# A change to a kernel

A Trainium2 kernel in raw Bass. Each change is traced through the code before it is run; then its result is given, and at the end why.

## The inputs

From the reference program:

~~~python
D_MODEL = 1024
BATCH = 1
SEQ = 1024
DEPTH = 1
DEC_BATCH = 8
DEC_SEQ = 1
PAST_LEN = 2048
PAGE_SIZE = 128
N_HEADS = 8
HEAD_DIM = 64
N_KV_HEADS = 2
GROUP = N_HEADS // N_KV_HEADS
ROT_DIM = HEAD_DIM // 4
ROPE_THETA = 500000.0
CMP_BLOCK = 32
CMP_STRIDE = 16
CMP_HIDDEN = 64
SEL_BLOCK = 64
N_SEL = 16
SEL_FORCE = 1.0e6
WINDOW = 512
Q_BLOCK = 128
D_RNN = D_MODEL
RNN_BLOCKS = 8
RNN_BW = D_RNN // RNN_BLOCKS
CONV_W = 4
RG_C = 8.0
N_EXPERTS = 64
TOP_K = 6
D_EXPERT = 256
D_SHARED = 256
ROUTED_SCALE = 2.5
MOE_BLOCK = 128
DN_ALPHA = (2.0 * DEPTH) ** 0.25
DN_BETA = (8.0 * DEPTH) ** -0.25
LN_EPS = 1e-5
Q_WIDTH = N_HEADS * HEAD_DIM
KV_WIDTH = 2 * N_KV_HEADS * HEAD_DIM
IN_SPLITS = (Q_WIDTH, KV_WIDTH, KV_WIDTH, KV_WIDTH, 3 * N_HEADS, D_RNN, D_RNN, D_MODEL, D_MODEL)
N_IN = sum(IN_SPLITS)
F32 = jnp.float32
kernel_name = 'hybrid_nsa_rglru_moe_deepnorm_step'
~~~

The reference program's inputs, by name, type and shape:

~~~text
x_prompt: float32 [1, 1024, 1024]
x_sample: float32 [8, 1, 1024]
cache_cmp_kv: float32 [1, 160, 128, 2, 2, 64]
cache_sel_kv: float32 [1, 160, 128, 2, 2, 64]
cache_win_kv: float32 [1, 8, 512, 2, 2, 64]
state_conv: float32 [1, 8, 3, 1024]
state_rnn: float32 [1, 8, 1024]
page_table: int32 [8, 16]
w_in: float32 [1, 1024, 5400]
conv_w: float32 [1, 4, 1024]
conv_b: float32 [1, 1024]
w_rg_a: float32 [1, 8, 128, 128]
b_rg_a: float32 [1, 1024]
w_rg_i: float32 [1, 8, 128, 128]
b_rg_i: float32 [1, 1024]
lru_lambda: float32 [1, 1024]
cmp_pos_k: float32 [1, 32, 64]
cmp_pos_v: float32 [1, 32, 64]
w_cmp_k1: float32 [1, 32, 64, 64]
w_cmp_k2: float32 [1, 64, 64]
w_cmp_v1: float32 [1, 32, 64, 64]
w_cmp_v2: float32 [1, 64, 64]
w_branch_attn: float32 [1, 512, 1024]
w_branch_rnn: float32 [1, 1024, 1024]
w_out: float32 [1, 1024, 1024]
ln1_g: float32 [1, 1024]
ln1_b: float32 [1, 1024]
w_router: float32 [1, 1024, 64]
router_bias: float32 [1, 64]
w_exp_gate: float32 [1, 64, 1024, 256]
w_exp_up: float32 [1, 64, 1024, 256]
w_exp_down: float32 [1, 64, 256, 1024]
w_sh_gate: float32 [1, 1024, 256]
w_sh_up: float32 [1, 1024, 256]
w_sh_down: float32 [1, 256, 1024]
ln2_g: float32 [1, 1024]
ln2_b: float32 [1, 1024]
~~~

## The kernel

This version passes the check below. Parts that the changes do not touch are left out, as marked.

~~~python
from contextlib import ExitStack
import numpy as np
import concourse.bass as bass
from concourse import mybir
F32 = mybir.dt.float32
I32 = mybir.dt.int32
U32 = mybir.dt.uint32
ALU = mybir.AluOpType
ACT = mybir.ActivationFunctionType
AX = mybir.AxisListType.X
P = 128
D = 1024
KT = D // P
SEQ = 1024
BD = 8
NTOK = SEQ + BD
NT = SEQ // P + 1
# ... lines 18 to 27 left out
C_G = C_U + D
C_A = C_G + D
C_B = C_A + D
CH = NTOK // 3
WINDOW = 512
NE = 64
TOPK = 6
# ... lines 35 to 41 stand in the diff
NEG = -1e30
ROUTED_SCALE = 2.5
def constants():
    p = np.arange(P, dtype=np.float64)[:, None]
    c = np.arange(P, dtype=np.float64)[None, :]
    parts = {}
    parts["ident"] = (p == c) * 1.0
# ... lines 49 to 71 left out
    where, at = {}, 0
# ... lines 73 to 82 left out
    def do(self, ins, sem=None):
        sem = self.chain if sem is None else sem
        ins.then_inc(sem, 1)
        self.count[sem.name] = self.count.get(sem.name, 0) + 1
        self.last = (sem, self.count[sem.name])
# ... lines 88 to 90 left out
    def step(self, ins, sem=None):
        self.do(ins, sem)
        self.settle()
# ... lines 94 to 101 left out
def attention_plan():
    units, per, qk, rel = [], {}, 0, 0
    G, lo = 0, 0
    for i in range(7, -1, -1):
        units.append(dict(i=i, kind="c", n=2, group=None, after=None))
        for j in range(4):
# ... lines 108 to 112 left out
            for p, (kind, c, t0, n) in enumerate(parts):
                u = dict(i=i, j=j, kind=kind, chunk=c, t0=t0, n=n, group=G, last=p == len(parts) - 1)
                if i >= 4:
                    u["after"] = per.get((G - 2, p))
# ... lines 117 to 130 left out
    at, n = [], 0
# ... lines 132 to 145 left out
def build(nc, a, o, x1_dram, y_dram):
    ctx = ExitStack()
    with ctx:
        arena = ctx.enter_context(nc.sbuf_tensor("arena", [P, 52736], F32))
        PS = ctx.enter_context(nc.psum_tensor("PS", [P, 8, 512], F32))
        names = {}
        def sem(name):
            if name not in names:
                names[name] = ctx.enter_context(nc.semaphore(name))
            return names[name]
        def isb(name, shape, dt=I32):
            return ctx.enter_context(nc.sbuf_tensor(name, shape, dt))
        def at(off, *shape):
            n = int(np.prod(shape))
            assert off + n <= 52736, (off, shape)
            v = arena[:, off:off + n]
            if len(shape) == 2:
                v = v.rearrange("p (a b) -> p a b", a=shape[0])
            elif len(shape) == 3:
                v = v.rearrange("p (a b c) -> p a b c", a=shape[0], b=shape[1])
            return v
# ... lines 167 to 170 left out
        ident = arena[:, 0:P]
# ... lines 172 to 258 left out
        RT = at(EB, KT, NTOK)
        mT = at(EB + 8256, KT, NTOK)
# ... lines 261 to 263 left out
        xc = at(E0 + 1060, NTOK)
        gg = at(E0 + 2092, 2, NTOK)
        rr, aa, th, ii, vv, hs = (at(E0 + 4156 + k * NTOK, NTOK) for k in range(6))
        orows = at(E0 + 11692, D)
# ... lines 268 to 273 left out
        sg = at(E0 + 8256, 2, NTOK)
        m1 = at(E0 + 8256 + 2064, NTOK)
        x1T = at(4000, KT, NTOK)
        x1tok = at(12256, NT, D)
        xr = at(21472, 2, D)
        lnw = at(25568, 4, D)
        st = at(29664, 2, 16)
        wout = at(42400, KT, D)
        assert E0 == 30784 and E0 + 8256 + 3 * NTOK <= 42400
# ... lines 283 to 285 left out
        wsd = at(48192, 2, D)
        shT = at(21472, 2, NTOK)
        sil = at(41088, NTOK)
# ... lines 289 to 312 left out
        wexd = at(38976, 2, 2, D)
        xg = at(43072, 2, D)
        xgT = at(45120, 2, KT, P)
        hsl = at(47168, 2, DE)
        hh_ = at(47680, 2, DE)
# ... lines 318 to 325 stand in the diff
        i8 = isb("i8", [P, 8], U32)
        dsti = isb("dsti", [P, 2, TOPK])
        rowb = isb("rowb", [P, 2, 8])
        slotall = isb("slotall", [P, P])
# ... lines 330 to 336 stand in the diff
        widx = rowb[:, 0, 0:2]
        wrow = at(29700, 2)
# ... lines 339 to 345 stand in the diff
        s_wtb = sem("wtb_in")
        cmpc_mm = sem("cmpc_mm")
        cmpc_ev = sem("cmpc_ev")
        x_turned = sem("x_turned")
        xT_ready = sem("xT_ready")
# ... lines 351 to 370 left out
        for name in ("gu_mm", "gu_free", "wex", "wexd", "xg", "xgT_mm", "xgT_ev", "yd", "ix", "pg"):
# ... lines 372 to 396 left out
        def rows_of(t):
            return P if t < NT - 1 else BD
        TAIL = [NT - 1] + list(range(NT - 1))
        ORDER = [NT - 1, NT - 2] + list(range(NT - 2))
        CT_AT = {j: 2 * (j - 2) for j in range(2, 6)}
        before = {n: 2 * NT + 3 * (2 + n // 2) + n + (1 if n % 2 == 0 else 3) for n in range(8)}
# ... lines 403 to 411 left out
        for b, (kind, _) in enumerate(stream):
# ... lines 413 to 418 left out
        def _(sp):
# ... lines 420 to 423 left out
            sp.dma_start(ident, a["consts"][:, 0:P]).then_inc(s_load[0], 16)
# ... lines 425 to 476 left out
            for k, nm in enumerate(("conv_b", "b_rg_a", "b_rg_i", "lru_lambda")):
                sp.dma_start(vrows[36 + k:37 + k], a[nm].rearrange("r (k c) -> r k c", c=P)).then_inc(sv, 16)
            sp.wait_ge(sem("dk2_used"), SEL_U + 1)
            for b, (kind, c0) in enumerate(stream):
# ... lines 481 to 499 left out
                if b == 2 * KT + RING + 2:
                    for m in met:
                        sp.wait_ge(m, 2)
                    sp.dma_start(wout, a["w_out"].rearrange("(k p) n -> p k n", p=P)).then_inc(s_load[1], 16)
            for m in met:
                sp.wait_ge(m, 3)
            def x_in(m):
                t = TAIL[m]
                n = rows_of(t)
# ... lines 509 to 512 left out
            for k, nm in enumerate(("ln1_g", "ln1_b", "ln2_g", "ln2_b")):
                sp.dma_start(lnw[:, k, :], a[nm].broadcast_to([P, D])).then_inc(sem("wrt_in"), 16)
            sp.dma_start(wrt, a["w_router"].rearrange("(k p) n -> p k n", p=P)).then_inc(sem("wrt_in"), 16)
            sp.dma_start(rb, a["router_bias"].broadcast_to([P, NE])).then_inc(sem("wrt_in"), 16)
            sp.dma_start(wsg, a["w_sh_gate"].rearrange("(k p) n -> p k n", p=P)).then_inc(s_load[3], 16)
            sp.dma_start(wsu, a["w_sh_up"].rearrange("(k p) n -> p k n", p=P)).then_inc(s_load[3], 16)
            for m, t in enumerate(TAIL):
                n = rows_of(t)
                if m + 2 < NT:
                    sp.wait_ge(sem("xr_used"), m + 1)
                    x_in(m + 2)
                sp.wait_ge(sem("x1_done"), m + 1)
                sp.dma_start(x1_dram[t * P:t * P + n, :], x1tok[0:n, t, :]).then_inc(sem("x1_out"), 16)
            sp.wait_ge(sem("mix_mm"), NT)
            sp.dma_start(wsd, a["w_sh_down"].rearrange("(k p) n -> p k n", p=P)).then_inc(s_load[2], 16)
            for s in range(2):
# ... lines 529 to 534 stand in the diff
            sp.wait_ge(sem("shT_done"), 2)
            for s in range(2):
                if s:
                    sp.wait_ge(sem("table_step"), 4)
                sp.dma_start(wexd[:, s, :, :].rearrange("p k n -> p (k n)"),
                             a["w_exp_down"][s].rearrange("(p k) n -> p (k n)", p=P)).then_inc(sem(f"wexd{s}"), 16)
# ... lines 541 to 547 stand in the diff
                sp.wait_ge(sem(f"gu_mm{s}"), i + 1)
                for w, name in ((wex[:, 0], "w_exp_gate"), (wex[:, 1], "w_exp_up")):
                    sp.dma_start(w[:, s, :, :].rearrange("p k n -> p (k n)"),
                                 a[name][bass.ds(x, 1), :, :].rearrange("u (p k) n -> (u p) (k n)", p=P)).then_inc(sem(f"wex{s}"), 16)
            def down_in(i, s, x):
                sp.wait_ge(sem("y_mm"), i * 2 + s + 1)
                sp.dma_start(wexd[:, s, :, :].rearrange("p k n -> p (k n)"),
                             a["w_exp_down"][bass.ds(x, 1), :, :].rearrange("u (p k) n -> (u p) (k n)", p=P)).then_inc(sem(f"wexd{s}"), 16)
            def spare_in(i, s):
                x = sp.value_load(blke[0:1, bass.ds(i * 2 + s, 1)], min_val=0, max_val=NE - 1)
                gate_up_in(i, s, x)
                down_in(i, s, x)
            with sp.Fori(1, NE // 2) as i:
                experts = [sp.value_load(blke[0:1, bass.ds(i * 2 + s, 1)], min_val=0, max_val=NE - 1) for s in range(2)]
                for s, x in enumerate(experts):
                    gate_up_in(i, s, x)
                for s, x in enumerate(experts):
                    down_in(i, s, x)
            for lo, hi in SPARE:
                with sp.If(blocks > 2 * lo):
                    with sp.Fori(lo, hi) as i:
                        with sp.If(i * 2 < blocks):
                            spare_in(i, 0)
                            with sp.If(i * 2 + 1 < blocks):
                                spare_in(i, 1)
# ... lines 573 to 581 stand in the diff
                dst = o["y_p"][t * P:(t + 1) * P, :] if n == P else o["y_s"]
                sp.dma_start(dst, x1tok[0:n, t, :]).then_inc(sem("y_out"), 16)
            sp.wait_ge(sem("y_out"), 16 * NT)
            sp.wait_ge(out_done, 12 * 16)
        @block.tensor
        def _(pe):
            E = Engine(pe, sem("pe_chain"), met[0], met[1:])
            mm = nc.tensor.matmul
            def turn(out, in_, n):
                return nc.tensor.transpose(out, in_, ident[0:n, 0:n])
# ... lines 592 to 597 left out
            def turn_x(t):
                n = rows_of(t)
                pe.wait_ge(s_x[t % 4], 16 * (t // 4 + 1))
                for hf in range(2):
                    bank = next_bank()
                    for k in range(4):
                        ins = turn(PS[:, bank, k * P:k * P + n], xin[0:n, t % 4, (hf * 4 + k) * P:(hf * 4 + k + 1) * P], n)
                    E.do(ins, x_turned)
                    turned_into.append([(xT_ready, 2 * t + hf + 1)])
            def turn_tile(m, groups):
                t = ORDER[m]
                n = rows_of(t)
                for g3 in groups:
                    if g3 == 0:
                        pe.wait_ge(tok_ev, m + 1)
                    elif g3 == 1:
# ... lines 614 to 617 left out
                    for k in range(4):
                        if g3 < 2:
                            src = (qtok, qrtok)[g3][0:n, m % 2, k * P:(k + 1) * P]
                        elif k < 2:
# ... lines 622 to 627 left out
            def project_cmp(t, k):
                return mm(PS[:, t % 4, 0:KV + 24], xT[:, k, t * P:(t + 1) * P], wta[:, k, :], start=k == 0, stop=k == KT - 1)
            def project_sample():
                strips = [(0, 0, wtb, 0, 256), (1, 0, wtb, 256, 512), (2, 0, wtb, 512, 896), (3, 0, wtb, 896, 1024), (3, 128, wta, 0, 280)]
                for k in range(KT):
                    for q, at_, w, c0, c1 in strips:
                        ins = mm(PS[32 * q:32 * q + BD, 5, at_:at_ + c1 - c0], xT[:, k, SEQ:NTOK], w[:, k, c0:c1], start=k == 0 and at_ == 0, stop=k == KT - 1, skip_group_check=True)
# ... lines 635 to 645 left out
            def cmp_hidden():
                pe.wait_ge(sem("ct_a"), 8)
                pe.wait_ge(sem("ct_d"), 8)
                for kv in range(2):
                    for p in range(8):
                        ins = mm(PS[:, 4, kv * 132:(kv + 1) * 132], W1[:, kv, p, :],
# ... lines 652 to 660 left out
            pe.wait_ge(s_load[0], 16)
# ... lines 662 to 910 left out
            for m in range(0, SEL_U + 2, 2):
# ... lines 912 to 914 left out
                if m >= 2:
# ... lines 916 to 921 left out
                    if s == GROUP:
                        pe.wait_ge(sem("dp_ready"), 2)
                        E.do(mm(PS[0:64, 4, 0:127], const("group", 64), Pc[0:64, :], start=True, stop=True), sem("ds_done"))
# ... lines 925 to 959 left out
            pe.wait_ge(sem("held"), 2)
# ... lines 961 to 1015 left out
            pe.wait_ge(s_load[1], 16)
# ... lines 1017 to 1064 left out
            pe.wait_ge(s_load[3], 32)
# ... lines 1066 to 1074 left out
            def per_tile(bank, lhs):
                M2 = Mm.rearrange("p t e -> p (t e)")
                mm(PS[:, bank, :], lhs, M2[:, 0:512], start=True, stop=True)
                E.do(mm(PS[:, bank + 1, 0:NE], lhs, M2[:, 512:576], start=True, stop=True), sem("table_mm"))
# ... lines 1079 to 1095 left out
            per_tile(6, const("before"))
# ... lines 1097 to 1110 left out
            pe.wait_ge(s_load[2], 16)
# ... lines 1112 to 1123 left out
            def turn_rows(i, s, first):
                pe.wait_ge(sem(f"xg{s}"), 16 * i + 16)
                for hf in range(2):
                    if not (first and s == 0):
                        pe.wait_ge(sem(f"xgT_ev{hf}"), 2 * i + s)
                    for k in range(4):
                        ins = turn(PS[:, hf, k * P:(k + 1) * P], xg[:, s, hf * 4 + k::8], P)
                    ins.then_inc(sem(f"xgT_mm{hf}"), 1)
            def gate_up(s, k0, k1):
                for k in range(k0, k1):
                    ins = mm(PS[:, 2 + s, :].rearrange("p (h n) -> p h n", h=2), xgT[:, s, k, :], wex[:, :, s, k, :], start=k == 0, stop=k == KT - 1)
# ... lines 1135 to 1140 left out
            def down(s, c):
                for k in range(2):
                    ins = mm(PS[:, 4 + 2 * s + c, :], hT[:, s, k, :], wexd[:, s, k, c * 512:(c + 1) * 512], start=k == 0, stop=k == 1)
                return ins
            blocks = pe.value_load(nblk[0:1, 0:1], min_val=NE, max_val=NBLK)
# ... lines 1146 to 1149 left out
                    pe.wait_ge(sem("xgT_ev0"), 2 * i + s + 1)
# ... lines 1151 to 1169 left out
            def spare(i, s):
                for hf in range(2):
                    pe.wait_ge(sem(f"xgT_ev{hf}"), 2 * i + 2 + s)
# ... lines 1173 to 1181 left out
                down(s, 1).then_inc(sem("y_mm"), 1)
                turn_rows(i + 1, s, False)
            for lo, hi in SPARE:
                with pe.If(blocks > 2 * lo):
                    with pe.Fori(lo, hi) as i:
                        with pe.If(i * 2 < blocks):
# ... lines 1188 to 1193 stand in the diff
            fn = nc.scalar.activation
            def copy(out, in_):
                return fn(out, in_, ACT.Copy)
            turned_from = [0]
            def take_bank():
                turned_from[0] += 1
                return 6 + (turned_from[0] - 1) % 2
            def x_T(t):
                n = rows_of(t)
                for hf in range(2):
                    act.wait_ge(x_turned, 2 * t + hf + 1)
                    E.do(copy(xT[:, hf * 4:hf * 4 + 4, t * P:t * P + n],
                              PS[:, take_bank(), :].rearrange("p (k c) -> p k c", k=4)[:, :, 0:n]), xT_ready)
            def tok_T(m, groups):
                t = ORDER[m]
                n = rows_of(t)
                for g3 in groups:
                    act.wait_ge(tok_turned, E.count.get(tokT_ready.name, 0) + 1)
                    k = 4 if g3 < 2 else 2
                    E.do(fn((qT, qrT, kvT)[g3][:, :, t * P:t * P + n],
                            PS[:, take_bank(), :].rearrange("p (k c) -> p k c", k=4)[:, 0:k, 0:n], ACT.Copy,
                            scale=SCALE if g3 < 2 else 1.0), tokT_ready)
# ... lines 1216 to 1222 left out
            def q_out(m):
                return qtok[0:rows_of(ORDER[m]), m % 2, :].rearrange("p (j g d) -> p g j d", j=4, g=2)
            x_T(0)
            for t in range(NT - 1):
# ... lines 1227 to 1229 left out
                E.do(fn(gate[:, t, :], PS[:, t % 4, KV:KV + 24], ACT.Sigmoid), cmpc_ev)
# ... lines 1231 to 1236 left out
            E.do(fn(gate[0:BD, NT - 1, :], PS[96:96 + BD, 5, 384:408], ACT.Sigmoid), tok_ev)
            for j in range(NT - 1):
# ... lines 1239 to 1250 left out
                if j == 6:
                    act.wait_ge(sem("hid_add"), 1)
                    for kv in range(2):
                        E.do(fn(gh[0:64, 2 * kv:2 * kv + 2, :], hidp[0:64, 2 * kv:2 * kv + 2, 0:63], ACT.Gelu_apprx_tanh, bias=cbias[0:64, kv:kv + 1]), cmp_ev if kv else None)
# ... lines 1255 to 1262 left out
            def exps(k):
# ... lines 1264 to 1275 left out
                for g in range(2):
                    E.do(fn(probs(u)[:, g, :, :], PS[:, b + g, 0:u["n"] * P].rearrange("p (t c) -> p t c", c=P), ACT.Exp,
                            bias=negm[:, h, kd, u["chunk"], g:g + 1], accum_out=sums[:, h, kd, u["chunk"], g:g + 1]), exp_done if g else None)
# ... lines 1279 to 1298 left out
            def softmax_exp(n, slot):
                act.wait_ge(sem("dmx_done"), slot + 1)
                E.step(fn(SS[0:64, 0:n], SS[0:64, 0:n], ACT.Exp, bias=sm[0:64, slot, 1:2], accum_out=sm[0:64, slot, 2:3]), sem("dexp_done"))
# ... lines 1302 to 1319 left out
            def gelu(b):
# ... lines 1321 to 1323 left out
                for kv in range(2):
                    E.do(fn(ghs[0:64, 2 * kv:2 * kv + 2, :], hid[0:64, 2 * kv:2 * kv + 2, :], ACT.Gelu_apprx_tanh, bias=cbias[0:64, kv:kv + 1]), sem("dg_done") if kv else None)
# ... lines 1326 to 1380 left out
            E.do(fn(SS[0:64, 1024:2049], SS[0:64, 1024:2049], ACT.Exp, bias=sm[0:64, 2, 1:2], accum_out=sm[0:64, 2, 3:4]), sem("dexp_done"))
# ... lines 1382 to 1388 left out
            E.do(fn(lam[:, 1, :], lam[:, 0, :], ACT.Exp, scale=-1.0), sem("vec_ev"))
# ... lines 1390 to 1394 left out
            for n in range(KT):
# ... lines 1396 to 1404 left out
                E.do(fn(gg[:, n % 2, :].rearrange("p (a b) -> p a b", a=3), PS[:, 3:6, 0:CH], ACT.Gelu_apprx_tanh), sem("g_ev"))
# ... lines 1406 to 1408 left out
                E.step(fn(rr.rearrange("p (a b) -> p a b", a=3), PS[:, 0:3, 0:CH], ACT.Sigmoid, bias=vec[:, n, 37:38]), sem("r_ev"))
                act.wait_ge(sem("i_mm"), n + 1)
                E.do(fn(ii.rearrange("p (a b) -> p a b", a=3), PS[:, 3:6, 0:CH], ACT.Sigmoid, bias=vec[:, n, 38:39]), sem("i_ev"))
                E.do(fn(aa, rr, ACT.Exp, scale=lam[:, 3, n:n + 1]))
                E.do(fn(th, rr, ACT.Tanh, scale=lam[:, 4, n:n + 1]), sem("a_done"))
                act.wait_ge(sem("v_done"), n + 1)
                E.do(fn(vv, vv, ACT.Sqrt), sem("sq_done"))
# ... lines 1416 to 1421 left out
            for n in range(KT):
                for h in range(2):
# ... lines 1424 to 1426 left out
                    E.do(fn(sg[:, h, :].rearrange("p (a b) -> p a b", a=3), PS[:, 0:3, 0:CH], ACT.Sigmoid), sem("sg_done"))
            E.meet()
            def x1_T(m):
                t = TAIL[m]
                n = rows_of(t)
                for hf in range(2):
                    gi = 2 * m + hf
                    act.wait_ge(sem("x1_T"), gi + 1)
                    E.do(copy(x1T[:, hf * 4:hf * 4 + 4, t * P:t * P + n],
                              PS[:, 4 + gi % 2, :].rearrange("p (k c) -> p k c", k=4)[:, :, 0:n]), sem("x1T_ev"))
            def scores(m):
                t = TAIL[m]
                n = rows_of(t)
                act.wait_ge(sem("lg_mm"), m + 1)
                E.do(fn(sc[0:n, t, :], PS[0:n, 6 + m % 2, 0:NE], ACT.Sigmoid), sem("lg_ev"))
            act.wait_ge(sem("mix_mm"), 1)
            for q in range(4):
                E.do(copy(x1tok[0:BD, NT - 1, q * 256:(q + 1) * 256], PS[32 * q:32 * q + BD, 0, 0:256]), sem("mix_ev") if q == 3 else None)
            for m in range(NT):
                n = rows_of(TAIL[m])
                act.wait_ge(sem("var_done"), m + 1)
                E.do(fn(st[0:n, m % 2, 14:15], st[0:n, m % 2, 13:14], ACT.Sqrt), sem("std_done"))
# ... lines 1449 to 1455 left out
            for hb in range(2):
# ... lines 1457 to 1459 left out
                E.do(fn(sil[:, 0:2 * CH].rearrange("p (a b) -> p a b", a=2), PS[:, 2:4, 0:CH], ACT.Silu))
                E.do(fn(sil[:, 2 * CH:NTOK], PS[:, 1, 0:CH], ACT.Silu), sem("sil_done"))
            act.nop().then_inc(sem("y_ev"), 2)
            act.wait_ge(sem("table_step"), 4)
            blocks = act.value_load(nblk[0:1, 0:1], min_val=NE, max_val=NBLK)
            def rows_T(b, s):
                act.wait_ge(sem("xgT_mm0"), b + 1)
                copy(xgT[:, s, 0:4, :], PS[:, 0, :].rearrange("p (k c) -> p k c", k=4)).then_inc(sem("xgT_ev0"), 1)
            def act_up(i, s):
                act.wait_ge(sem(f"gu_mm{s}"), i + 2)
                act.wait_ge(sem(f"gu_free{s}"), i + 1)
                fn(hsl[:, s, :], PS[:, 2 + s, 0:DE], ACT.Silu).then_inc(sem("sl_done"), 1)
                hidden_T(i, s)
            def act_down(i, s, first=False):
                act.wait_ge(sem("y_mm"), 2 * i + s + 3)
                if not first:
                    act.wait_ge(sem(f"yd{s}"), 16 * i)
                act.wait_ge(sem(f"wg{s}"), 16 * i + 16)
                fn(ysb[:, s, 512:1024], PS[:, 5 + 2 * s, :], ACT.Copy, scale=wrow[:, s:s + 1]).then_inc(sem("y_ev"), 1)
                rows_T(2 * i + 2 + s, s)
            def act_turn(i, first):
                for s in range(2):
                    act_up(i, s)
                for s in range(2):
                    act_down(i, s, first)
# ... lines 1485 to 1495 left out
                act_turn(i, False)
            for lo, hi in SPARE:
                with act.If(blocks > 2 * lo):
                    with act.Fori(lo, hi) as i:
                        with act.If(i * 2 < blocks):
# ... lines 1501 to 1520 stand in the diff
            def rope(x1, x2, y1, y2, cs_, sn_, tmp):
                E.do(tt(tmp[0], x1, cs_, ALU.mult))
                E.do(tt(tmp[1], x2, sn_, ALU.mult))
                E.do(tt(tmp[2], x2, cs_, ALU.mult))
                E.step(tt(tmp[3], x1, sn_, ALU.mult))
                E.do(tt(y1, tmp[0], tmp[1], ALU.subtract))
            def rope_keys(m):
                t = ORDER[m]
                n = rows_of(t)
# ... lines 1530 to 1536 left out
            def rope_queries(m):
                t = ORDER[m]
                n = rows_of(t)
# ... lines 1540 to 1734 left out
            other = sm[0:64, 3, 0:33].unsqueeze(1).broadcast_to([64, 33, 33])
# ... lines 1736 to 1787 left out
            def decode_out():
                dve.wait_ge(sem("dt_done"), SEL_U + 4)
                for g in range(2):
                    src = PS[GP[g], 6, 0:2 * P].rearrange("p (s q r) -> p r s q", s=2, q=4)[:, 4 * g:4 * g + 4, :, :]
                    E.step(V.tensor_copy(AT[GP[g], :, SEQ:NTOK].rearrange("p j (s q) -> p j s q", s=2), src))
            for n in range(KT):
# ... lines 1794 to 1798 left out
                E.do(ts(xc[:, 0:SEQ], ucb[:, 0:SEQ], cw(0), vec[:, n, 36:37], ALU.mult, ALU.add))
                E.step(ts(xc[:, SEQ:NTOK], ucs[:, :, 0], cw(0), vec[:, n, 36:37], ALU.mult, ALU.add))
                for k in range(1, 4):
                    E.do(stt(xc[:, 0:SEQ], ucb[:, k:k + SEQ], cw(k), xc[:, 0:SEQ], ALU.mult, ALU.add))
                    E.step(stt(xc[:, SEQ:NTOK], ucs[:, :, k], cw(k), xc[:, SEQ:NTOK], ALU.mult, ALU.add))
# ... lines 1804 to 1811 left out
                E.step(V.reciprocal(vv, vv))
                E.step(stt(vv, th, 2.0, vv, ALU.mult, ALU.mult), sem("v_done"))
# ... lines 1814 to 1816 left out
                E.do(V.tensor_tensor_scan(hs[:, 0:SEQ], aa[:, 0:SEQ], ii[:, 0:SEQ], 0.0, ALU.mult, ALU.add))
                E.step(tt(hs[:, SEQ:NTOK], aa[:, SEQ:NTOK], vec[:, n, 24:32], ALU.mult))
                E.step(tt(hs[:, SEQ:NTOK], hs[:, SEQ:NTOK], ii[:, SEQ:NTOK], ALU.add))
                E.do(V.tensor_copy(stg[:, 11:20], hs[:, SEQ - 1:NTOK]))
# ... lines 1821 to 1833 left out
            def stats(y, s):
                E.do(V.bn_stats(s[:, 0:6], y[:, 0:512]))
                E.step(V.bn_stats(s[:, 6:12], y[:, 512:1024]))
                E.step(V.bn_aggr(s[:, 12:14], s[:, 0:12]))
                E.step(ts(s[:, 13:14], s[:, 13:14], EPS, None, ALU.add), sem("var_done"))
            def choose(t):
                n = rows_of(t)
                dve.wait_ge(sem("lg_ev"), TAIL.index(t) + 1)
# ... lines 1842 to 1849 left out
                E.step(V.tensor_reduce(wk[0:n, 0:1], wfin[0:n, t, 0:TOPK], AX, ALU.add))
                E.step(V.reciprocal(wk[0:n, 1:2], wk[0:n, 0:1]))
                E.step(ts(wfin[0:n, t, 0:TOPK], wfin[0:n, t, 0:TOPK], wk[0:n, 1:2], ROUTED_SCALE, ALU.mult, ALU.mult), sem("M_done"))
            def one_hot(t):
                n = rows_of(t)
# ... lines 1855 to 1860 stand in the diff
                y, s = x1tok[0:n, t, :], st[0:n, m % 2, :]
                dve.wait_ge(sem("mix_mm"), m + 1)
                dve.wait_ge(s_xin[m % 2], 32 + 16 * (m // 2 + 1))
                if m == 0:
                    dve.wait_ge(sem("mix_ev"), 1)
                    E.step(stt(y, xr[0:n, 0, :], ALPHA, y, ALU.mult, ALU.add), sem("xr_used"))
                else:
                    E.step(stt(y.rearrange("p (a b) -> p a b", a=2), xr[0:n, m % 2, :].rearrange("p (a b) -> p a b", a=2), ALPHA,
                               PS[0:n, 2 * (m % 2):2 * (m % 2) + 2, :], ALU.mult, ALU.add), sem("xr_used"))
                stats(y, s)
                if m == 0:
                    dve.wait_ge(sem("wrt_in"), 96)
                E.step(stt(y, y, s[:, 12:13], lnw[0:n, 0, :], ALU.subtract, ALU.mult))
                dve.wait_ge(sem("std_done"), m + 1)
                E.step(V.reciprocal(s[:, 15:16], s[:, 14:15]))
                E.do(stt(y, y, s[:, 15:16], lnw[0:n, 1, :], ALU.mult, ALU.add), sem("x1_done"))
                if m == 1:
                    dve.wait_ge(sem("wrt_in"), 96)
                if m >= 1:
                    choose(TAIL[m - 1])
            choose(TAIL[NT - 1])
# ... lines 1882 to 1888 left out
            for k in range(2, 9):
                E.step(stt(nbl, total, 128.0 * k + 0.5, nbl, ALU.is_gt, ALU.add))
# ... lines 1891 to 1897 left out
            E.step(stt(lift, pos, 127.5, step8.unsqueeze(1).broadcast_to([P, NT, NE]), ALU.is_gt, ALU.mult))
            E.step(tt(pos, pos, lift, ALU.add))
            E.step(tt(pos, pos, ebase.unsqueeze(1).broadcast_to([P, NT, NE]), ALU.add))
            def hidden(hb):
# ... lines 1902 to 1904 left out
                E.step(tt(shT[:, hb, 2 * CH:NTOK], PS[:, 0, 0:CH], sil[:, 2 * CH:NTOK], ALU.mult), sem("shT_done"))
            for t in range(NT):
                n = rows_of(t)
# ... lines 1908 to 1917 left out
            E.step(stt(tabb[:, 1:2], const("row"), NE - 0.5, const("row"), ALU.is_lt, ALU.mult))
            E.step(ts(ridx[:, 0:NE], cs, tabb[:, 0:1], None, ALU.is_le))
            E.step(V.tensor_reduce(wk[:, 2:3], ridx[:, 0:NE], AX, ALU.add))
            E.step(stt(ridx[:, 0:1], wk[:, 2:3], float(NE - 1), tabb[:, 1:2], ALU.min, ALU.add), sem("table_step"))
# ... lines 1922 to 1928 left out
            for t in range(NT):
                n = rows_of(t)
# ... lines 1931 to 1942 left out
            E.step(ts(tabf[:, 0, :], PS[:, 6, 0:P], 0.5, SKIP, ALU.is_lt, ALU.mult))
            E.step(stt(tabf[:, 1, :], PS[:, 6, 0:P], -1.0, tabf[:, 0, :], ALU.add, ALU.add))
            E.step(V.tensor_copy(slotall[:, :], tabf[:, 1, :]))
            E.step(ts(tokall[:, :], slotall[:, :], 3, None, ALU.logical_shift_right), sem("table_step"))
            dve.wait_ge(sem("x1_out"), 16 * NT)
            for t in range(NT):
                n = rows_of(t)
                dve.wait_ge(sem("shd_mm"), t + 1)
                x2 = x1tok[0:n, t, :].rearrange("p (a b) -> p a b", a=2)
                E.do(stt(x2, x2, ALPHA, PS[0:n, 2 * (t % 2):2 * (t % 2) + 2, :], ALU.mult, ALU.add), sem("acc_done"))
# ... lines 1953 to 1955 left out
            blocks = dve.value_load(nblk[0:1, 0:1], min_val=NE, max_val=NBLK)
# ... lines 1957 to 1962 left out
            def dve_down(i, s, first=False):
                dve.wait_ge(sem("y_mm"), 2 * i + s + 3)
                if not first:
                    dve.wait_ge(sem(f"yd{s}"), 16 * i)
# ... lines 1967 to 1969 left out
            def dve_turn(i, first):
                for s in range(2):
                    dve_up(i, s)
                for s in range(2):
                    dve_down(i, s, first)
# ... lines 1975 to 1981 left out
                dve_turn(i, False)
            for lo, hi in SPARE:
                with dve.If(blocks > 2 * lo):
                    with dve.Fori(lo, hi) as i:
                        with dve.If(i * 2 < blocks):
# ... lines 1987 to 2009 stand in the diff
            def pages(out, cache, b, landed):
                G.indirect_dma_start(out=out.rearrange("p s c -> p (s c)"), out_offset=None, in_=cache.rearrange("n (q s) c -> (n q) (s c)", s=16),
                                     in_offset=bass.IndirectOffsetOnAxis(ap=pgidx[:, b:b + 1], axis=0)).then_inc(landed, 16)
            pool.wait_ge(sem("pg_ready"), 1)
            pool.wait_ge(cmp_ev, 2)
            for b in range(2):
                pages(cmp_page[b], a["cmp"], b, sem(f"pg{b}"))
            for k, u in enumerate(UNITS):
                pool.wait_ge(coef_done, N_COEF[last_of(k)])
                if u["kind"] == "c":
                    pc = cmp_probs(u["i"])[:, :, :, 0:63]
                    G.tensor_tensor(pc, pc, coefc[:, u["i"] % 2].unsqueeze(3).broadcast_to([P, 2, 4, 63]), ALU.mult).then_inc(scale_done, 1)
                else:
                    h, kd = u["group"] % 2, "sw".index(u["kind"])
                    for g in range(2):
                        v = probs(u)[:, g, :, :]
                        ins = G.tensor_scalar(v, v, coef[:, h, kd, u["chunk"], g:g + 1], 1.0, ALU.mult, ALU.mult)
# ... lines 2027 to 2049 left out
            for t0, t1, r in hold0:
                ins = G.tensor_copy(r, sel_page[0][:, t0:t1, P:2 * P])
            ins.then_inc(sem("held"), 1)
            pool.wait_ge(sem("held"), 1)
# ... lines 2054 to 2057 left out
            G.tensor_copy(hold1, sel_page[1][:, :, P:2 * P]).then_inc(sem("held"), 1)
            pool.wait_ge(sem("held"), 2)
# ... lines 2060 to 2062 left out
            G.memset(wrow[:, :], 0.0).then_inc(sem("held"), 1)
            G.memset(xg.rearrange("p a b -> p (a b)"), 0.0).then_inc(sem("held"), 1)
            pool.wait_ge(sem("held"), 4)
            pool.wait_ge(sem("table_step"), 4)
            pool.wait_ge(sem("x1_out"), 16 * NT)
            blocks = pool.value_load(nblk[0:1, 0:1], min_val=NE, max_val=NBLK)
            def rows_in(i, s, n, first):
                if not first:
                    pool.wait_ge(sem("xgT_mm1"), i * 2 + s - 1)
                G.tensor_tensor(pause[:, 0:1], izero[:, 0:1], izero[:, 0:1], ALU.add)
                G.tensor_tensor(idxs[:, s:s + 1], tokall[:, bass.ds(i * 2 + s, 1)], izero[:, 0:1], ALU.add).then_inc(sem(f"ix{s}"), 1)
                pool.wait_ge(sem(f"ix{s}"), n)
                G.tensor_tensor(pause[:, 1:2], izero[:, 0:1], izero[:, 0:1], ALU.add)
                G.indirect_dma_start(out=xg[:, s, :], out_offset=None, in_=x1_dram,
                                     in_offset=bass.IndirectOffsetOnAxis(ap=idxs[:, s:s + 1], axis=0),
                                     bounds_check=NTOK - 1, oob_is_err=False).then_inc(sem(f"xg{s}"), 16)
            def weights_in(s):
# ... lines 2080 to 2100 stand in the diff
                    rows_in(i + 1, s, i * 3 + 3, False)
# ... lines 2102 to 2111 stand in the diff
            for s in range(2):
                G.tensor_tensor(widx[:, s:s + 1], slotall[:, s:s + 1], izero[:, 0:1], ALU.add).then_inc(sem(f"ix{s}"), 1)
                pool.wait_ge(sem(f"ix{s}"), 2)
                weights_in(s)
            turn(0, True)
            with pool.Fori(1, NE // 2) as i:
                turn(i)
            for lo, hi in SPARE:
                with pool.If(blocks > 2 * lo):
                    with pool.Fori(lo, hi) as i:
                        with pool.If(i * 2 < blocks):
# ... lines 2123 to 2132 stand in the diff
         ("win_p", (WINDOW, KV), (1, 1, WINDOW, 2, 2, HD)), ("win_s", (BD, WINDOW, KV), (1, BD, WINDOW, 2, 2, HD)),
         ("conv_p", (3, D), (1, 1, 3, D)), ("conv_s", (BD, 3, D), (1, BD, 3, D)),
         ("rnn_p", (1, D), (1, 1, D)), ("rnn_s", (BD, D), (1, BD, D))]
def kernel(**inputs):
    import numpy as _np
    import concourse.bacc as _bacc
# ... lines 2139 to 2141 left out
    shaped = {
        "x_prompt": v["x_prompt"].reshape(SEQ, D), "x_sample": v["x_sample"].reshape(BD, D),
        "cmp": v["cache_cmp_kv"].reshape(NPOOL, PAGE, KV), "sel": v["cache_sel_kv"].reshape(NPOOL, PAGE, KV),
        "win": v["cache_win_kv"].reshape(BD, WINDOW, KV), "state_conv": v["state_conv"].reshape(BD, 3, D),
        "state_rnn": v["state_rnn"].reshape(BD, D), "page_table": v["page_table"],
# ... lines 2147 to 2164 left out
    x1_dram = nc.dram_tensor("x1_rows", (NTOK, D), _mybir.dt.float32, kind="Internal").ap()
    y_dram = nc.dram_tensor("expert_rows", (NBLK, P, D), _mybir.dt.float32, kind="Internal").ap()
    build(nc, a, o, x1_dram, y_dram)
    r = _run(nc, [arrays], core_ids=[0])
    return tuple(r.results[0][f"out_{name}"].reshape(final) for name, _, final in _OUTS)
~~~

## The check

Each version is built for the chip and then run in the instruction-level simulator with its race detector on. The run must end, and the outputs must be finite and agree with the reference within bounds. A version can fail by a data race, a semaphore race, a deadlock, NaN or inf, wrong values, a read of memory that it has not written, or a refusal by the build. The simulator fills memory that was never written with NaN and refuses most reads of bytes that still belong to an earlier tile.

## Change 1, to the kernel above

~~~diff
--- before.py
+++ after.py
@@ -35,7 +35,7 @@
 DE = 256
 NBLK = 112
 SPARE = ((NE // 2, NE // 2 + 2), (NE // 2 + 2, NE // 2 + 8), (NE // 2 + 8, NBLK // 2))
-SKIP = 16384.0
+SKIP = 32768.0
 SCALE = HD ** -0.5
 ALPHA = 2.0 ** 0.25
 EPS = 1e-5
@@ -318,8 +318,13 @@
         hT = at(48192, 2, 2, P)
         ysb = at(48704, 2, D)
         ACC0 = 16
-        y_rows = y_dram.rearrange("b p d -> (b p) d")[0:ACC0 + NTOK, :]
-        acc_rows = y_rows[ACC0:, :]
+        ACC = [ACC0, ACC0 + NTOK]
+        y_rows = y_dram.rearrange("b p d -> (b p) d")[0:ACC0 + 2 * NTOK, :]
+        acc_rows = [y_rows[r0:r0 + NTOK, :] for r0 in ACC]
+        other = at(30784, NT, D)
+        spill = at(4000, 2, D)
+        tsm = at(29704, 4, 6)
+        eps = at(29702, 1)
         wtab = y_dram.rearrange("b p d -> (b p d) ()")[0:NTOK * 8, :]
         assert NTOK * 8 <= ACC0 * D
         pgidx = isb("pgidx", [P, BD])
@@ -330,7 +335,7 @@
         tokall = isb("tokall", [P, P])
         idxs = isb("idxs", [P, 2])
         dsts = isb("dsts", [P, 2])
-        izero = isb("izero", [P, 2])
+        izero = isb("izero", [P, 3])
         pause = isb("pause", [P, 2])
         blke = isb("blke", [1, P])
         nblk = isb("nblk", [1, 4])
@@ -339,7 +344,7 @@
         met = [sem("pe_met"), sem("act_met"), sem("dve_met")]
         s_load = [sem(f"load{k}") for k in range(5)]
         s_const = s_load[4]
-        Y_IN = {m: (s_load[k], 48 if k == 3 else 32) for k, m in enumerate((0, 1, 2, 4, 6))}
+        Y_IN = {m: (s_load[k], 64 if k == 3 else 48) for k, m in enumerate((0, 1, 2, 4, 6))}
         s_x = [sem(f"x_in{k}") for k in range(4)]
         s_xin = s_x[2:4]
         s_wta = sem("wta_in")
@@ -529,6 +534,10 @@
                 for h, name in enumerate(("w_exp_gate", "w_exp_up")):
                     sp.dma_start(wex[:, h, s, :, :].rearrange("p k n -> p (k n)"),
                                  a[name][s].rearrange("(p k) n -> p (k n)", p=P)).then_inc(sem(f"wex{s}"), 16)
+            sp.wait_ge(sem("held"), 4)
+            for t in range(NT):
+                n = rows_of(t)
+                sp.dma_start(acc_rows[1][t * P:t * P + n, :], xg[0:n, 0, :]).then_inc(sem("zero_out"), 16)
             sp.wait_ge(sem("M_done"), NT)
             sp.dma_start(wtab[0:SEQ * 8, :].rearrange("(t p k) o -> p t (k o)", p=P, k=8), wfin[:, 0:NT - 1, :]).then_inc(sem("wt_out"), 16)
             sp.dma_start(wtab[SEQ * 8:NTOK * 8, :].rearrange("(p k) o -> p (k o)", k=8), wfin[0:BD, NT - 1, :]).then_inc(sem("wt_out"), 16)
@@ -541,7 +550,7 @@
             for t in range(NT):
                 n = rows_of(t)
                 sp.wait_ge(sem("acc_done"), t + 1)
-                sp.dma_start(acc_rows[t * P:t * P + n, :], x1tok[0:n, t, :]).then_inc(sem("x2_out"), 16)
+                sp.dma_start(acc_rows[0][t * P:t * P + n, :], x1tok[0:n, t, :]).then_inc(sem("x2_out"), 16)
             blocks = sp.value_load(nblk[0:1, 0:1], min_val=NE, max_val=NBLK)
             landed = [sp.value_load(nblk[0:1, 1 + s:2 + s], min_val=8 * NE, max_val=8 * NBLK) for s in range(2)]
             def gate_up_in(i, s, x):
@@ -573,9 +582,11 @@
             for s in range(2):
                 sp.wait_ge(sem(f"yd{s}"), landed[s])
             sp.wait_ge(sem("x2_out"), 16 * NT)
-            sp.dma_start(x1tok[0:BD, NT - 1, :], acc_rows[SEQ:NTOK, :]).then_inc(Y_IN[0][0], 16)
+            for to, rows in ((x1tok, acc_rows[0]), (other, acc_rows[1])):
+                sp.dma_start(to[0:BD, NT - 1, :], rows[SEQ:NTOK, :]).then_inc(Y_IN[0][0], 16)
             for (m, (s, _)), hi in zip(list(Y_IN.items())[1:], list(Y_IN)[2:] + [NT]):
-                sp.dma_start(x1tok[:, m - 1:hi - 1, :], acc_rows[(m - 1) * P:(hi - 1) * P, :].rearrange("(t p) d -> p t d", p=P)).then_inc(s, 16)
+                for to, rows in ((x1tok, acc_rows[0]), (other, acc_rows[1])):
+                    sp.dma_start(to[:, m - 1:hi - 1, :], rows[(m - 1) * P:(hi - 1) * P, :].rearrange("(t p) d -> p t d", p=P)).then_inc(s, 16)
             for m, t in enumerate(TAIL):
                 n = rows_of(t)
                 sp.wait_ge(sem("fin_done"), m + 1)
@@ -1188,6 +1199,18 @@
                             spare(i, 0)
                             with pe.If(i * 2 + 1 < blocks):
                                 spare(i, 1)
+            for hf in range(2):
+                pe.wait_ge(sem(f"xgT_ev{hf}"), blocks + 2)
+            for m, t in enumerate(TAIL):
+                n = rows_of(t)
+                if m in Y_IN:
+                    pe.wait_ge(*Y_IN[m])
+                if m >= 4:
+                    pe.wait_ge(sem("normed"), m - 3)
+                for c in range(2):
+                    for k, rows in enumerate((x1tok, other)):
+                        ins = mm(PS[0:n, 2 * (m % 4) + c, :], ident[0:n, 0:n], rows[0:n, t, c * 512:(c + 1) * 512], start=k == 0, stop=k == 1)
+                E.do(ins, sem("summed"))
         @block.scalar
         def _(act):
             E = Engine(act, sem("act_chain"), met[1], (met[0], met[2]))
@@ -1501,20 +1524,28 @@
                             spare(i, 0)
                             with act.If(i * 2 + 1 < blocks):
                                 spare(i, 1)
-            for m, t in enumerate(TAIL):
-                n = rows_of(t)
-                s, y = st[0:n, m % 2, :], x1tok[0:n, t, :]
-                act.wait_ge(sem("var_done"), NT + m + 1)
-                E.do(fn(s[:, 14:15], s[:, 13:14], ACT.Sqrt), sem("std_done"))
-                act.wait_ge(sem("mean_done"), m + 1)
-                E.do(fn(y, y, ACT.Identity, bias=s[:, 0:1], scale=s[:, 15:16]), sem("normed"))
+            for m in range(NT + 1):
+                if m < NT:
+                    n = rows_of(TAIL[m])
+                    y, u = PS[0:n, 2 * (m % 4):2 * (m % 4) + 2, :].rearrange("p a b -> p (a b)"), tsm[0:n, m % 4, :]
+                    act.wait_ge(sem("summed"), m + 1)
+                    E.step(fn(spill[0:n, m % 2, :], y, ACT.Identity, accum_out=u[:, 0:1]))
+                    E.step(fn(u[:, 1:2], u[:, 0:1], ACT.Copy, scale=-1.0 / D))
+                    E.step(fn(spill[0:n, m % 2, :], y, ACT.Square, bias=u[:, 1:2], accum_out=u[:, 2:3]))
+                    E.do(fn(u[:, 3:4], u[:, 2:3], ACT.Sqrt, bias=eps[0:n, :], scale=1.0 / D), sem("std_done"))
+                if m:
+                    n, t = rows_of(TAIL[m - 1]), TAIL[m - 1]
+                    y, u = PS[0:n, 2 * ((m - 1) % 4):2 * ((m - 1) % 4) + 2, :].rearrange("p a b -> p (a b)"), tsm[0:n, (m - 1) % 4, :]
+                    act.wait_ge(sem("mean_done"), m)
+                    E.do(fn(x1tok[0:n, t, :], y, ACT.Identity, bias=u[:, 5:6], scale=u[:, 4:5]), sem("normed"))
         @block.vector
         def _(dve):
             E = Engine(dve, sem("dve_chain"), met[2], (met[0], met[1]))
             V = nc.vector
             tt, ts, stt = V.tensor_tensor, V.tensor_scalar, V.scalar_tensor_tensor
             E.do(V.memset(izero[:, 0:1], 0))
-            E.do(V.memset(izero[:, 1:2], ACC0))
+            E.do(V.memset(izero[:, 1:2], ACC[0]))
+            E.do(V.memset(izero[:, 2:3], ACC[1]))
             dve.wait_ge(s_const, 16)
             cosv = const("cos").rearrange("p (t c) -> p t c", c=8)
             sinv = const("sin").rearrange("p (t c) -> p t c", c=8)
@@ -1855,6 +1886,7 @@
                 E.step(tt(oh[0:n, :, :], const("exp", n).unsqueeze(1).broadcast_to([n, TOPK, NE]),
                           idxf[0:n, t, 0:TOPK].unsqueeze(2).broadcast_to([n, TOPK, NE]), ALU.is_equal))
             E.do(V.memset(Mm[:, NT - 1, :], 0.0))
+            E.do(V.memset(eps, EPS))
             E.step(V.memset(wfin.rearrange("p t k -> p (t k)"), 0.0))
             for m, t in enumerate(TAIL):
                 n = rows_of(t)
@@ -1987,23 +2019,15 @@
                             spare(i, 0)
                             with dve.If(i * 2 + 1 < blocks):
                                 spare(i, 1)
-            def scaled_out(m):
-                n = rows_of(TAIL[m])
-                y = x1tok[0:n, TAIL[m], :]
+            for m, t in enumerate(TAIL):
+                n = rows_of(t)
+                y, u = x1tok[0:n, t, :], tsm[0:n, m % 4, :]
+                dve.wait_ge(sem("std_done"), NT + m + 1)
+                E.step(V.reciprocal(u[:, 4:5], u[:, 3:4]))
+                E.do(tt(u[:, 5:6], u[:, 1:2], u[:, 4:5], ALU.mult), sem("mean_done"))
                 dve.wait_ge(sem("normed"), m + 1)
-                E.do(tt(y, y, lnw[0:n, 2, :], ALU.mult), sem("scaled"))
-            for m, t in enumerate(TAIL):
-                n = rows_of(t)
-                s = st[0:n, m % 2, :]
-                if m in Y_IN:
-                    dve.wait_ge(*Y_IN[m])
-                stats(x1tok[0:n, t, :], s)
-                if m:
-                    scaled_out(m - 1)
-                dve.wait_ge(sem("std_done"), NT + m + 1)
-                E.step(V.reciprocal(s[:, 15:16], s[:, 14:15]))
-                E.do(stt(s[:, 0:1], s[:, 12:13], -1.0, s[:, 15:16], ALU.mult, ALU.mult), sem("mean_done"))
-            scaled_out(NT - 1)
+                E.step(tt(y, y, lnw[0:n, 2, :], ALU.mult))
+                E.do(tt(y, y, lnw[0:n, 3, :], ALU.add), sem("fin_done"))
         @block.gpsimd
         def _(pool):
             G = nc.gpsimd
@@ -2080,21 +2104,17 @@
                 G.indirect_dma_start(out=wrow[:, s:s + 1], out_offset=None, in_=wtab,
                                      in_offset=bass.IndirectOffsetOnAxis(ap=widx[:, s:s + 1], axis=0),
                                      bounds_check=NTOK * 8 - 1, oob_is_err=False).then_inc(sem(f"wg{s}"), 16)
-            def rows_out(i, s, first=False):
+            def rows_out(i, s):
                 pool.wait_ge(sem("y_ev"), i * 2 + s + 3)
                 pool.wait_ge(sem("y_ev2"), i * 2 + s + 3)
-                if s:
-                    pool.wait_ge(sem("yd0"), 16 * i + 16)
-                elif not first:
-                    pool.wait_ge(sem("yd1"), 16 * i)
                 G.tensor_tensor(pause[:, 0:1], izero[:, 0:1], izero[:, 0:1], ALU.add)
-                G.tensor_tensor(dsts[:, s:s + 1], tokall[:, bass.ds(i * 2 + s, 1)], izero[:, 1:2], ALU.add).then_inc(sem(f"ix{s}"), 1)
+                G.tensor_tensor(dsts[:, s:s + 1], tokall[:, bass.ds(i * 2 + s, 1)], izero[:, 1 + s:2 + s], ALU.add).then_inc(sem(f"ix{s}"), 1)
                 G.tensor_tensor(widx[:, s:s + 1], slotall[:, bass.ds(i * 2 + s + 2, 1)], izero[:, 0:1], ALU.add).then_inc(sem(f"ix{s}"), 1)
                 pool.wait_ge(sem(f"ix{s}"), i * 3 + 5)
                 G.tensor_tensor(pause[:, 1:2], izero[:, 0:1], izero[:, 0:1], ALU.add)
                 G.indirect_dma_start(out=y_rows, out_offset=bass.IndirectOffsetOnAxis(ap=dsts[:, s:s + 1], axis=0),
                                      in_=ysb[:, s, :], in_offset=None,
-                                     bounds_check=ACC0 + NTOK - 1, oob_is_err=False, compute_op=ALU.add).then_inc(sem(f"yd{s}"), 16)
+                                     bounds_check=ACC0 + 2 * NTOK - 1, oob_is_err=False, compute_op=ALU.add).then_inc(sem(f"yd{s}"), 16)
                 weights_in(s)
             def turn(i, first=False):
                 for s in range(2):
@@ -2102,10 +2122,11 @@
                 if first:
                     pool.wait_ge(sem("x2_out"), 16 * NT)
                 for s in range(2):
-                    rows_out(i, s, first)
+                    rows_out(i, s)
             def spare(i, s):
                 rows_in(i + 1, s, i * 3 + 3, False)
                 rows_out(i, s)
+            pool.wait_ge(sem("zero_out"), 16 * NT)
             for s in range(2):
                 rows_in(0, s, 1, True)
             pool.wait_ge(sem("wt_out"), 32)
@@ -2123,10 +2144,6 @@
                             spare(i, 0)
                             with pool.If(i * 2 + 1 < blocks):
                                 spare(i, 1)
-            for m, t in enumerate(TAIL):
-                y = x1tok[0:rows_of(t), t, :]
-                pool.wait_ge(sem("scaled"), m + 1)
-                G.tensor_tensor(y, y, lnw[0:rows_of(t), 3, :], ALU.add).then_inc(sem("fin_done"), 1)
 _OUTS = [("y_p", (SEQ, D), (1, SEQ, D)), ("y_s", (BD, D), (BD, 1, D)),
          ("cmp_p", (SEQ, KV), (1, 1, SEQ, 2, 2, HD)), ("cmp_s", (BD, KV), (1, BD, 1, 2, 2, HD)),
          ("sel_p", (SEQ, KV), (1, 1, SEQ, 2, 2, HD)), ("sel_s", (BD, KV), (1, BD, 1, 2, 2, HD)),
~~~

### Trace

1. Hunks in order.
- `SKIP` goes from 16384 to 32768.
- `ACC = [16, 1048]` makes two accumulators in `y_dram`. New arena views are `other` (30784 to 40000), `spill` (4000 to 6048), `tsm` (29704 to 29728) and `eps` (29702).
- `izero` becomes `[P, 3]`, and the `Y_IN` thresholds become 48/64.
- sync: `held` wait and nine zero stores from `xg` on `zero_out`; `x2_out` stores go to accumulator 0; final loads fill `x1tok` and `other`.
- tensor: waits `xgT_ev0/1`, then identity sums into banks 0 to 7 on `summed`.
- scalar: statistics by `accum_out`, normalisation from PSUM into `x1tok`.
- vector: `izero` column 2, `eps`, then reciprocal, product, gain and bias, with `fin_done`.
- gpsimd: `rows_out` loses its `yd0`/`yd1` waits, takes `izero[:, 1 + s:2 + s]` and bound 2079; a `zero_out` wait is added; the closing adds go.

2. Skipped rows. An empty slot gives `32768 - 1 = 32767` in `slotall`, and shifting by 3 gives 4095. With offsets 16 or 1048 that is 4111 or 5143, above 2079. The `x1_dram` bound 1031 and the `wtab` bound 8255 reject it too. The old 2047 + 16 = 2063 would have passed the new bound, so the larger value is needed. Real tokens reach 1031 + 1048 = 2079, the last legal row. `y_dram` has 112 × 128 = 14336 rows.

3. Zero fill. Does `xg` hold zeros when sync reads it? The memset of `xg` carries the fourth printed `held` increment, and sync waits for 4, the total that the pool itself waits for. Nine stores cover rows 0 to 1023 and then 8 more, 1032 in all. `xg` is first rewritten by `rows_in(0, ...)`, which now follows `pool.wait_ge(sem("zero_out"), 16 * NT)`. All nine stores must land for 144, so a shared semaphore does no harm. The waits before the memset are partly left out; the printed DMAs that sync had still to issue (`wt_out`, `wexd`, `x2_out`) feed nothing that the printed memset lines wait on. No cycle appears.

4. Removed waits. The Trainium skill's DMA page says that an accumulating DMA reads its destination and writes it later, with nothing holding the bytes between. Can two accumulates on one accumulator overlap? Trips i-1 and i for s=0 both hit rows 16 to 1047. Before `rows_out(i, 0)`, the pool waits `y_ev >= 2i + 3`. That increment comes from `act_down(i, 0)`, which first waits `yd0 >= 16 * i`, so trip i-1 has landed in full. For i=0 there is no predecessor and `x2_out` is waited for. For i=1, s=1 the wait is `y_ev >= 6`: 2 from the nop, then 4 blocks, the fourth being this one, behind `yd1 >= 16`. At i=31, s=0 it is 65, behind `yd0 >= 496`. `dve_down` prints the same `yd` wait. Streams s=0 and s=1 run together but on disjoint rows.

5. Could the two scatters count as overlapping because both name `out=y_rows`? In the passing code `weights_in(s)` follows the scatter with no `yd` wait and gathers from `wtab`, inside the same `y_rows` view. That pair also shares only the named view, not the rows touched. Actual rows differ here: 16 to 1047 against 1048 to 2079.

6. Index buffers behind those removed waits. `dsts[:, s]` is rewritten in trip i; the scatter that read it is covered by `yd_s >= 16i` through `y_ev`. `widx[:, s]` is covered by `act_down` waiting `wg{s}` at `16 * i + 16`. The `ix{s}` count per s runs 1, 2, 3, 5 at trip 0, matching `i * 3 + 5`.

7. Space of `other`. It ends at 40000, while `wexd` starts at 38976, so 1024 words of `wexd` slot 0 are shared, along with the expert weights below (the `wex` line is left out). Is anything there still read? The loads follow `yd0` and `yd1` at `landed`; each last scatter follows the `down` matmuls through `y_mm`, and PE matmuls run in order, so `gate_up` is past too. Look-ahead for block i+1 touches `xg` at 43072 and up, outside. `spill` lies in `x1T`, whose shared-expert matmuls precede the loops on PE. `tsm` and `eps` clear `wrow` (29700, 29701) and `st` (to 29696); other tenants around 29704 are on left-out lines.

8. Final load counts. `s_load[0]` has 16 from `ident`, [1] 16 from `wout`, [2] 16 from `wsd`, [3] 32 from `wsg` and `wsu`, and `s_const` a waited 16. Two loads add 32: 48, 48, 48, 64, 48. These equal `Y_IN`. Ranges are tiles 0; 1-2 (m=2, hi=4); 3-4; 5-7, plus tile 8 for m=0.

   Correction to the m=1 range: hi=2 gives `0:1`, tile 0, as listed.

9. PSUM entry. Banks 0 to 7 hold the last block's products. PE waits `xgT_ev{hf} >= blocks + 2`. Each block ends in `rows_T`, with two initial ones, so the count is blocks + 2. In `act_down` the read of `PS[:, 5 + 2 * s]` precedes `rows_T`, and the ScalarE queue is strict FIFO; `hsl` reads come earlier still. The vector half's body is partly left out, but PE's printed waits in `spare` use the same counts for both halves.

10. Bank rotation. Tile m uses banks `2*(m%4)` and the next. Tile 4 reuses banks 0-1 after `normed >= 1`, the last read of tile 0; tile 8 waits 5. Each output is 512 fp32, one bank, with `start` on the first and `stop` on the second, and c=0 and c=1 groups sit in different banks. Only the last matmul increments `summed`; the TensorE page says matmuls complete in program order.

11. Scalar and vector chain. Can they lock? Scalar at m=0 gives `std_done` NT+1; vector answers `mean_done` 1; scalar at m=1 needs `summed` 2, free of `normed`, then sets `normed` 1. At m=4, `summed` 5 needs `normed` 1, already set. At m=9 only tile 8 is finished, on `mean_done` 9. `tsm` slot m%4 returns at m=4 after `mean_done` 3 or more, past tile 0's readers. Each dependent scalar read follows an `E.step`.

12. Arithmetic. Column 1 is -sum/1024; Square with that bias sums squared deviations; Sqrt takes that over 1024 plus `eps`. Column 4 is its reciprocal, column 5 is -mean times it, and Identity gives the normalised row. `eps` is set on vector before the first `var_done`, which scalar has consumed. Gain and bias then run on vector, separated by `E.step`, and `fin_done` reaches NT for sync.

13. Weighing. No fault stands. The riskiest access is the scatter without the cross waits, closed by `act.wait_ge(sem(f"yd{s}"), 16 * i)` ahead of `y_ev`. What stays unproved is the left-out arena tenancy near 29702 and the pool waits before `held`. The forecast is that the version passes.

Verdict before the run: it passes the check (chance of passing: 84 in 100).

### Result

The version passed the check.

## Why change 1 passed

A near version failed with a data race:

~~~text
PsumBankConflict: PSUM bank conflict (core 0): PE WRITE(PS) and the earlier Activation READ(PS) both use PSUM bank 0, partitions 0-31, and nothing orders them: the earlier instruction is Activation instruction #984 and engine PE is only synchronized with Activation instructions through #983.
Prior Instruction I-8505 : ACT Activation wait:S[xgT_mm0]>=R[Activation_tmp_8494] out=[dt.float32@arena_set+45120:[[52736, 128], [1, 512]]] in=[dt.float32@PS_set:[[4096, 128], [1, 512]], 0, 1, 0] func=ActivationFunctionType.Copy  update:S[xgT_ev0]++1
[cut]
~~~

From that version to this one:

~~~diff
--- before.py
+++ after.py
@@ -1200,4 +1200,6 @@
                             with pe.If(i * 2 + 1 < blocks):
                                 spare(i, 1)
+            for hf in range(2):
+                pe.wait_ge(sem(f"xgT_ev{hf}"), blocks + 2)
             for m, t in enumerate(TAIL):
                 n = rows_of(t)
~~~

The easiest place to break is bank 0, where the sum for the first tile begins: `2 * (m % 4) + c` is 0 at m=0. Every block ends on the scalar engine with `rows_T(2 * i + 2 + s, s)`, a look-ahead copy out of `PS[:, 0, :]`. For the last block, 2i+s = blocks-1. The tensor engine's own wait before transposing is `2 * i + 2 + s`, which is blocks+1. That last copy raises `xgT_ev0` to blocks+2, a value no earlier wait asks for.

The loads behind `Y_IN` do not cover it. They follow `yd0` and `yd1`, whose scatters follow `y_ev`, and `y_ev` is raised by the `ysb` copy just before `rows_T`. The message fits: PE was synchronized through Activation #983 (likely that `ysb` copy), and #984 is printed as the copy that updates `xgT_ev0`.

`pe.wait_ge(sem(f"xgT_ev{hf}"), blocks + 2)` closes bank 0, and with hf=1 the vector engine's likely counterpart on bank 1, which the message does not name.

The rule that decides is the message's: two engines on one PSUM bank and partitions with nothing ordering them. The Trainium skill's PSUM page agrees, saying hardware neither arbitrates nor stalls. On a chip: not run.

The trace in hindsight. Step 9 decided it: it names the wait, recounts blocks + 2, and places the read of bank 5+2s before `rows_T`, whose own copy is the last read of bank 0. Step 13 ranks the scatter as riskiest instead; step 4's `yd` chain closes that too.

False: step 9, "Banks 0 to 7 hold the last block's products". One block's gate/up and down products use banks 2+s, 4+2s and 5+2s; banks 0 and 1 hold look-ahead transposes.

Steps resting on left-out lines include the scalar engine's `spare` body in steps 4 and 9, the two initial `rows_T` calls and the vector half in step 9, the waits before `held` in step 3, and the arena tenants in step 7. The pass settles these for the simulator, along with step 5's doubt about the two scatters sharing `y_rows`.

To carry over. When new matmuls reuse PSUM banks after a software-pipelined loop, count the last look-ahead evacuation of each bank and check that the tensor engine waits for that final increment; a chain through output stores may stop one instruction short of it.
